# A change to a kernel

A Trainium2 kernel in raw Bass. Each change is traced through the code before it is run; then its result is given, and at the end why.

## The inputs

From the reference program:

~~~python
D_MODEL = 2048
BATCH = 1
SEQ = 256
DEPTH = 1
D_RNN = 2048
RNN_BLOCKS = 16
RNN_BLOCK_W = D_RNN // RNN_BLOCKS
CONV_W = 4
LRU_C = 8.0
HEAD_DIM = 128
HEADS_PER_GROUP = 8
DILATED_GROUPS = ((128, 1), (512, 4), (2048, 16))
N_GROUPS = len(DILATED_GROUPS)
N_ATTN_HEADS = N_GROUPS * HEADS_PER_GROUP
D_QKV = N_ATTN_HEADS * HEAD_DIM
D_ATTN_OUT = HEADS_PER_GROUP * HEAD_DIM
ATTN_BLOCK = 128
ROPE_THETA = 500000.0
ROT_DIM = HEAD_DIM // 4
NORM_EPS = 1e-6
SPLIT_SIZES = (D_RNN, D_RNN, D_QKV, D_QKV, D_QKV, D_ATTN_OUT, D_MODEL, D_MODEL)
D_IN_TOTAL = 2 * D_RNN + 3 * D_QKV + D_ATTN_OUT + 2 * D_MODEL
DEPTH_2 = 2
CHUNK = 64
Q_BLOCK = 128
EPS = 1e-6
N_BRANCH = 3
BRANCH_WIDTH = D_MODEL // 2
A_NOPE = 128
A_ROPE = 64
A_V = 128
A_HEADS = BRANCH_WIDTH // A_V
A_Q_RANK = D_MODEL // 4
A_KV_RANK = D_MODEL // 8
A_ROPE_THETA = 10000.0
B_DK = 64
B_DV = 128
B_HEADS = BRANCH_WIDTH // B_DV
B_ROT = B_DK // 4
B_ROPE_THETA = 500000.0
C_DH = 128
C_LEFT_CHUNKS = 8
def setup_inputs(seed=0):
    out = dict(first_inputs(seed))
    for name, value in second_inputs(seed + 1).items():
        if name != "x":
            out[name + "_2"] = value
    return out
def setup_inputs(seed=0):
    import zlib
    import numpy as np
    out = dict(_drawn_inputs(seed))
    spreads = {}
    factors = {'b_rg': 8.0,
     'b_ig': 8.0,
     'ln_post_g': 3.62,
     'g_pre_2': 6.128,
     'a_g_cq_2': 8.0,
     'a_g_ckv_2': 8.0,
     'a_g_q_2': 8.0,
     'a_g_k_2': 8.0,
     'b_g_q_2': 8.0,
     'b_g_k_2': 8.0,
     'b_lam_2': 3.01,
     'b_g_sub_2': 8.0,
     'c_g_q_2': 8.0,
     'c_g_k_2': 8.0,
     'c_rel_bias_2': 6.784}
    for name, (base, spread) in spreads.items():
        noise = np.random.default_rng([zlib.crc32(name.encode()), seed]).standard_normal(out[name].shape)
        drawn = base * np.exp(spread * noise) if base else spread * noise
        out[name] = jnp.asarray(drawn.astype(out[name].dtype))
    for name, factor in factors.items():
        out[name] = (out[name] * factor).astype(out[name].dtype)
    return out
~~~

## The kernel

This version passes the check below. Parts that the changes do not touch are left out, as marked.

~~~python
from contextlib import ExitStack
import numpy as np
import concourse.bass as bass
from concourse import mybir
F32 = mybir.dt.float32
F32R = mybir.dt.float32r
ALU = mybir.AluOpType
ACT = mybir.ActivationFunctionType
AX = mybir.AxisListType
P = 128
S = 256
D = 2048
NT = D // P
UC = 2048
CH = 256
NCH = D // CH
# ... lines 17 to 20 left out
RNN_X, RNN_G, QKV, D_QKV = 0, 2048, 4096, 3072
# ... lines 22 to 25 left out
A_CQ, A_CKV, A_KR, A_Z = 0, 512, 768, 832
# ... lines 27 to 32 left out
V_PRE, V_CW, V_CB, V_BR, V_BI, V_LAM, V_POST, N_V1 = 0, 16, 80, 96, 112, 128, 144, 160
W_PRE, W_CQ, W_CKV, W_AQN, W_AQR, W_AKN, W_AKR = 0, 16, 20, 22, 23, 24, 25
# ... lines 35 to 41 left out
        first, _, last = word[len(what):].partition("-")
# ... lines 43 to 71 left out
U_RX, U_RG, U_GR, U_YR, U_P1 = 0, 16, 32, 48, 64
C_RX, C_RG, C_GR, C_YR, C_P1 = 0, 8, 16, 24, 32
U_YA = U_P1 + PAIRS * units("1")
C_YA = C_P1 + PAIRS * CHUNKS["1"]
U_WO, C_WO = U_YA + 8, C_YA + 8
U_L, C_L = U_WO + 16, C_WO + 8
# ... lines 78 to 84 left out
        LU[_n], LC[_n] = LU_BR[_k] + 8, LC_BR[_k] + 8
LU_WO, LC_WO = LU_BR["C"] + 8, LC_BR["C"] + 8
LU_N, LC_N = LU_WO + 16, LC_WO + 8
# ... lines 88 to 94 stand in the diff
        self.eng, self.sem, self.base, self.n = eng, sem, 0, 0
    def done(self, ins):
        ins.then_inc(self.sem, 1)
        self.n += 1
        self.eng.wait_ge(self.sem, self.base + self.n)
# ... lines 100 to 107 left out
def build(nc, xT, w_in, w_gate, w_rnn, w_att, w_o, w_in2, w_uq, w_ukv, w_br, w_out2,
          vec1, vec2, blam, consts, tabs, bias_c, outT):
    ctx = ExitStack()
    with ctx:
        def sb(name, cols, dt=F32):
            return ctx.enter_context(nc.sbuf_tensor(name, [P, cols], dt))
        def sem(name):
            return ctx.enter_context(nc.semaphore(name))
        raw = sb("raw", 2 * UC)
# ... lines 117 to 125 left out
        v1 = sb("v1", N_V1)
# ... lines 127 to 131 left out
        hl4 = hl[:, :].rearrange("p (s h n) -> p s h n", s=2, h=2)
        h3 = hT[:, :].rearrange("p (t n) -> p t n", n=512)
        u3 = uT[:, :].rearrange("p (t n) -> p t n", n=512)
        x3 = xres[:, :].rearrange("p (t n) -> p t n", n=S)
        m3 = mix[:, :].rearrange("p (t n) -> p t n", n=S)
        g3 = gat[:, :].rearrange("p (t n) -> p t n", n=S)
# ... lines 138 to 140 left out
        quarters = [slice(4 * q, 4 * q + 4) for q in range(4)]
# ... lines 142 to 152 left out
        sq_sum, sq_new, scale = nt3[:, 0:2, :], nt3[:, 2:4, :], nt3[:, 8, :]
# ... lines 154 to 165 left out
        raw_landed = [[sem(f"raw_landed{j}{h}") for h in range(2)] for j in range(2)]
        x_landed = [sem(f"x_landed{q}") for q in range(4)]
        vec_landed, cst_landed, tab_landed, rw_landed, lam_landed, out_stored = (
            sem(n) for n in ("vec_landed", "cst_landed", "tab_landed", "rw_landed", "lam_landed", "out_stored"))
        hi_done, lo_done, half_done = sem("hi_done"), sem("lo_done"), sem("half_done")
        corr_copied, evac_done = sem("corr_copied"), sem("evac_done")
        bank_done, bank_copied, bank_stored = sem("bank_done"), sem("bank_copied"), sem("bank_stored")
# ... lines 173 to 180 stand in the diff
        sp_exp, sp_done, sp_y = sem("sp_exp"), sem("sp_done"), sem("sp_y")
        g_sig = sem("g_sig")
        z_sig, sq_hi, sq_ready, ones_ready, norm_done, r_ready, normed, rot_done, qk_ready = (
            sem(n) for n in ("z_sig", "sq_hi", "sq_ready", "ones_ready", "norm_done", "r_ready", "normed", "rot_done", "qk_ready"))
        scores_done, max_ready, exp_done, probs_ready, tr_done, pt_ready, pv_done = (
            sem(n) for n in ("scores_done", "max_ready", "exp_done", "probs_ready", "tr_done", "pt_ready",
                             "pv_done"))
        o_ready, o_hi, u_ready = sem("o_ready"), sem("o_hi"), sem("u_ready")
# ... lines 189 to 195 left out
        block = ctx.enter_context(nc.Block())
# ... lines 197 to 242 left out
        def _(sp):
            def load(u, j, src, n=UC, apart=None, halves=(0, 1)):
                k, half = src.shape[0] // (2 * P), src.shape[0] // 2
                for h in halves:
                    sp.wait_ge(lo_done, 2 * u + h + 1)
                    a = j % 2 * UC + h * (apart or n // 2)
                    sp.dma_start(raw[:, a:a + n // 2].rearrange("p (k n) -> p k n", k=k),
                                 src[half * h:half * h + half, :].rearrange("(k p) n -> p k n", p=P))\
                        .then_inc(raw_landed[j % 2][h], 16)
            def wide(u, j, w, col, k0=0):
                load(u, j, w[bass.ds(k0, 1024), bass.ds(col, CH)])
            def product(w, col, u0, first=0, end=NCH):
# ... lines 255 to 260 stand in the diff
                        wide(u0 + 2 * i + j, j, w, (2 * i + j) * CH)
            def rnn_weights(h):
                if h:
                    sp.wait_ge(rc_mm, 8)
                for j in range(2):
                    sp.dma_start(x3[:, 8 + 4 * j:12 + 4 * j, :].rearrange("p t n -> p (t n)"),
# ... lines 267 to 278 stand in the diff
            rnn_weights(1)
            product(w_in, RNN_G, U_RG, 6)
            product(w_in, G_RNN, U_GR)
            product(w_rnn, 0, U_YR)
            sp.dma_start(tab[:, :], tabs[0]).then_inc(tab_landed, 16)
# ... lines 284 to 296 left out
            def layer_vectors(l):
                sp.wait_ge(u_ready, 2 * (PAIRS + 12 * l))
                sp.dma_start(v2[:, :], vec2[l * P:l * P + P, :]).then_inc(vec_landed, 16)
                sp.dma_start(nt3[:, 9, :], blam[l * P:l * P + P, :]).then_inc(lam_landed, 16)
            layer_vectors(0)
            product(w_o, 0, U_WO)
            for l in range(2):
                ul = U_L + l * LU_N
                def wide2(u, j, col, k0):
                    load(u, j, w_in2[bass.ds(l * D + k0, 1024), bass.ds(col, CH)])
# ... lines 307 to 312 stand in the diff
                                .rearrange("p h (k n) -> p h k n", n=P)
                            for h in range(2):
                                sp.wait_ge(lo_done, 2 * (ul + 2 * c + j) + h + 1)
                                for e, landed in enumerate((raw_landed[j][h], kr_landed[j][h])):
# ... lines 317 to 368 left out
        def _(pe):
            def mm(out, lhsT, rhs, start, stop):
                return nc.tensor.matmul(out, lhsT, rhs, start=start, stop=stop, skip_group_check=True)
            def split_view(j, n):
                return [hl4[:, j % 2, h, :].rearrange("p (k n) -> p k n", n=n) if UC % n == 0 else
                        hl4[:, j % 2, h, 0:UC // n * n].rearrange("p (k n) -> p k n", n=n) for h in range(2)]
            def feature_major(b, subs, wh, wl, op, ks, start, stop, base):
                for n, k in enumerate(ks):
                    for s in range(subs):
                        mm(pg3[:, b + s, :], wh[:, k - base, s * P:s * P + P], op[:, k, :], start and n == 0, False)
                    for s in range(subs):
                        ins = mm(pg3[:, b + s, S:], wl[:, k - base, s * P:s * P + P], op[:, k, 0:S], False,
                                 stop and n == len(ks) - 1)
                return ins
            def token_major(b, hiw, both, op, ks, start, stop, base):
                for n, k in enumerate(ks):
                    for s in range(2):
                        mm(pg3[:, b + s, :], op[:, k, s * P:s * P + P], both[:, k - base], start and n == 0, False)
                    for s in range(2):
                        ins = mm(pg3[:, b + s, S:], op[:, k, S + s * P:S + s * P + P], hiw[:, k - base], False,
                                 stop and n == len(ks) - 1)
                return ins
            def apart_view(j, n):
# ... lines 392 to 398 stand in the diff
                wh, wl = split_view(j, CH)
                if form == "r":
                    wh, wl = (w.rearrange("p h (k n) -> p h k n", n=P) for w in apart_view(j, 512))
                for h in halves:
                    pe.wait_ge(lo_done, 2 * u + h + 5)
                    if first and h == 0 and c is not None:
# ... lines 405 to 416 stand in the diff
                            ins = feature_major(b, subs, wh[:, h], wl[:, h], op, ks, begin, end, base + 4 * h)
                        elif form == "t":
                            ins = token_major(b, wh, both_view(j, CH), op, ks, begin, end, base)
                        else:
                            ins = feature_major(b, subs, wh, wl, op, ks, begin, end, base)
                    ins.then_inc(half_done, 1)
            def product(u0, c0, op, ready, by_bank=False):
                chunks = NCH // 2 - by_bank
                with pe.Fori(0, chunks) as i:
                    for j in range(2):
                        for k in range(2):
                            unit(u0 + 4 * i + 2 * j + k, k, c0 + 2 * i + j, j, op, k == 0, k == 1,
                                 ready=(lambda ks: ready(ks[0] // 4)) if j == 0 else None)
                if by_bank:
                    for c in (NCH - 2, NCH - 1):
                        unit(u0 + 2 * c, 0, c0 + c, c, op, True, False)
                        if c < NCH - 1:
                            unit(u0 + 2 * c + 1, 1, c0 + c, c, op, False, True)
                    last_unit_by_bank(u0 + 2 * NCH - 1, op)
            def last_unit_by_bank(u, op):
                wh, wl = split_view(1, CH)
                pe.wait_ge(lo_done, 2 * u + 6)
                for s in range(2):
                    col = slice(s * P, s * P + P)
# ... lines 441 to 446 left out
            def h_split(n):
                return lambda q: pe.wait_ge(h_ready, 4 * n + q + 1)
            def half_product(u0, c0, count):
                with pe.Fori(0, NCH // 2) as i:
                    for j in range(2):
                        unit(u0 + 2 * i + j, j, c0 + 2 * i + j, j, u3, True, True, form="k",
                             ready=lambda ks: pe.wait_ge(u_ready, count - 7 + ks[-1]))
            def post_sum():
# ... lines 455 to 457 left out
                for t in range(2):
                    pe.wait_ge(n_last, t + 1)
                    ins = nc.tensor.matmul(pa3[:, 3, 0:S], ones, sq_new[:, t, :], start=False, stop=t == 1)
                ins.then_inc(n_mean, 1)
# ... lines 462 to 469 stand in the diff
                for k in range(4):
                    t = 4 * (q % 2) + k
                    if q:
                        pe.wait_ge(rc_sig, 4 * q + k - 3)
                    for j in range(2):
                        w = xres[:, (8 + 4 * j) * S:(12 + 4 * j) * S]
# ... lines 476 to 489 stand in the diff
                for _, q in rec_pe[c]:
                    recurrence_gates(q)
            product(U_YR, C_YR, u3, lambda q: pe.wait_ge(ru_ready, 1 + q))
# ... lines 493 to 577 left out
            def pair(kind, l, p, u, c, bank=0):
# ... lines 579 to 583 left out
                for what, j in EVENTS[kind]:
# ... lines 585 to 601 left out
                    elif what in "uh":
                        n, halves = (j, (0, 1)) if what == "u" else (j // 2, (j % 2,))
# ... lines 604 to 634 left out
                pair("1", 0, p, U_P1 + p * units("1"), C_P1 + p * CHUNKS["1"])
            half_product(U_YA, C_YA, 2 * PAIRS)
            product(U_WO, C_WO, h3, lambda q: pe.wait_ge(mix_ready, 1 + q), by_bank=True)
# ... lines 638 to 644 stand in the diff
                            nc.tensor.matmul(pa3[:, 0, 0:S], ones, m3[:, 6 + t, :], start=t == 0, stop=t == 3)
                        for t in range(2):
                            nc.tensor.matmul(pa3[:, 0, S:], ones, m3[:, 10 + t, :], start=t == 0, stop=t == 1,
                                             skip_group_check=True)
                        nc.tensor.matmul(pa3[:, 1, 0:S], blk, m3[:, 12, :], start=True, stop=True).then_inc(a_sum, 1)
                    for j in range(2):
# ... lines 651 to 661 stand in the diff
                for kind in "ABC":
                    turns = 2 if kind == "A" else 1
                    with pe.Fori(0, PAIRS // turns) as i:
# ... lines 665 to 668 left out
                product(ul + LU_WO, cl_ + LC_WO, h3, lambda q: pe.wait_ge(mix_ready, 4 * l + 5 + q),
                        by_bank=l == 1)
        @block.scalar
        def _(act):
            steps = Steps(act, act_steps)
            def hi(u0, j, halves=(0, 1), n=UC // 2):
                landed = 8 * u0 + 16 * (j // 2 + 1)
                for h in halves:
                    if not (isinstance(u0, int) and u0 + j < 2):
                        act.wait_ge(half_done, 2 * (u0 + j) + h - 3)
                    act.wait_ge(raw_landed[j % 2][h], landed)
# ... lines 680 to 687 stand in the diff
                    .then_inc(corr_copied, 1 + skipped)
            def copy_corr_by_bank(u_last, c, n):
                act.wait_ge(bank_done, n + 1)
                act.wait_ge(evac_done, c + 1)
                nc.scalar.activation(cr[:, 1, 0, :], pg3[:, 2, S:], ACT.Copy).then_inc(bank_copied, 1)
                act.wait_ge(half_done, 2 * u_last + 2)
                nc.scalar.activation(cr[:, 1, 1, :], pg3[:, 3, S:], ACT.Copy).then_inc(corr_copied, 1)
            def product(u0, c0, gates=None):
                with act.Fori(0, NCH // 2) as i:
                    if gates is not None:
                        gate_sigmoid(i, c0, gates)
                    for j in range(2):
                        hi(u0 + 4 * i, 2 * j + 2)
                        copy_corr(u0 + 4 * i + 2 * j + 1, c0 + 2 * i + j, j)
                        hi(u0 + 4 * i, 2 * j + 3)
# ... lines 703 to 721 left out
            def squares(out, q):
                nc.scalar.activation(out[:, quarters[q], :], x3[:, quarters[q], :], ACT.Square).then_inc(n_sq, 1)
            def norm_scale(n):
                act.wait_ge(n_mean, n + 1)
                rsqrt(scale, pa3[:, 3, 0:S], 1.0 / D, n_rs)
            def split_h(n, src, parts):
                for q in parts:
                    act.wait_ge(n_val, 4 * n + q + 1)
                    nc.scalar.activation(h3[:, quarters[q], 0:S], src[:, quarters[q], :], ACT.Copy).then_inc(n_hi, 1)
            def gained(out, x, gain, tiles):
                for t in tiles:
                    ins = nc.scalar.activation(out[:, t, 0:S], x[:, t, :], ACT.Identity, scale=gain[:, t:t + 1])
                return ins
# ... lines 735 to 740 left out
            def recurrence(step, q):
# ... lines 742 to 780 left out
                elif step == "gs":
                    act.wait_ge(evac_done, C_RG + 2 * q + 2 + 2)
                    act.wait_ge(rc_scan, q // 2 + 2)
                    nc.scalar.activation(rec_gate[q], g3[:, quarters[q], :], ACT.Sigmoid).then_inc(rc_gs, 1)
                elif step == "split":
                    act.wait_ge(rc_val, q + 1)
# ... lines 787 to 807 stand in the diff
            for c in range(2 * NCH):
                hi(U_RG + 2 * c, 2)
                copy_corr(U_RG + 2 * c + 1, C_RG + c, c)
                hi(U_RG + 2 * c, 3)
# ... lines 812 to 816 left out
            def exponentials(kind, e, hd):
                nmax, lsum, _ = head_stats(kind, e)
# ... lines 819 to 831 left out
            def pair(kind, l, p, u, c, bank=0):
                pi = pi_of(kind, l, p)
                ends = chunk_of_unit(kind)
                for what, j in ACT_EVENTS[kind]:
                    hd = 2 * pi + j
                    if kind == "A" and what in "uh":
                        n, halves = (j, (0, 1)) if what == "u" else (j // 2, (j % 2,))
# ... lines 839 to 847 left out
                    elif what in "uh":
                        n, halves = (j, (0, 1)) if what == "u" else (j // 2, (j % 2,))
# ... lines 850 to 894 left out
            for c in range(NCH):
                hi(U_WO + 2 * c, 2)
                if c < NCH - 1:
                    copy_corr(U_WO + 2 * c + 1, C_WO + c, c)
                    hi(U_WO + 2 * c, 3)
                    act.wait_ge(evac_done, C_WO + c + 3)
                    gained(m3, g3, post, tiles_of(c)).then_inc(y_scaled, 1)
            copy_corr_by_bank(U_WO + 2 * NCH - 1, C_WO + NCH - 1, 0)
            hi(U_L, 1, (0,))
# ... lines 904 to 931 stand in the diff
                        act.wait_ge(evac_done, cl_ + 4 + 2)
                        nc.scalar.activation(m3[:, 6:12, :], m3[:, 0:6, :], ACT.Square)
                        nc.scalar.activation(m3[:, 12, :], kr, ACT.Square).then_inc(a_sq, 1)
# ... lines 935 to 969 left out
        def _(dve):
            steps = Steps(dve, dve_steps)
            tt, stt = nc.vector.tensor_tensor, nc.vector.scalar_tensor_tensor
            def lo(u0, j, halves=(0, 1), n=UC // 2):
                for h in halves:
                    dve.wait_ge(hi_done, 2 * (u0 + j) + h + 1)
                    a = h * UC // 2
                    tt(hl4[:, j % 2, 1, a:a + n], raw[:, bass.ds(j % 2 * UC + a, n)],
                       hl4[:, j % 2, 0, a:a + n].bitcast(F32), ALU.subtract).then_inc(lo_done, 1)
# ... lines 979 to 990 left out
            def product(u0, c0, dest):
                with dve.Fori(0, NCH // 2) as i:
                    for j in range(2):
                        lo(u0 + 4 * i, 2 * j + 2)
                        store(c0 + 2 * i + j, j, dest[:, bass.ds(4 * i + 2 * j, 2), :])
                        lo(u0 + 4 * i, 2 * j + 3)
# ... lines 997 to 1015 left out
            def mixed_half_product(u0, c0, gates, splits):
                def mix_lo(i):
                    dve.wait_ge(mix_hi, splits + i + 1)
                    tiles = slice(4 * i, 4 * i + 4)
# ... lines 1020 to 1035 left out
            def gained_lo(gain, tiles, n):
                dve.wait_ge(hp_hi, n)
                for t in tiles:
                    ins = stt(u3[:, t, S:], x3[:, t, :], gain[:, t:t + 1], u3[:, t, 0:S].bitcast(F32),
                              ALU.mult, ALU.subtract)
                ins.then_inc(hp_ready, 1)
            def normed_tiles(out, gain, q):
                for t in range(4 * q, 4 * q + 4):
                    ins = stt(out[:, t, :], x3[:, t, :], gain[:, t:t + 1], scale, ALU.mult, ALU.mult)
                ins.then_inc(n_val, 1)
            def h_lo(h, src, q):
# ... lines 1047 to 1061 stand in the diff
            def over(table, n):
                return table.unsqueeze(1).broadcast_to([table.shape[0], n, S])
            def decay():
                la = v1[:, V_LAM:V_LAM + 16]
# ... lines 1066 to 1082 left out
            def convolution(q):
                _, _, xc, mq = rec(q)
# ... lines 1085 to 1093 left out
            def recurrence(step, q):
# ... lines 1095 to 1117 left out
                else:
                    dve.wait_ge(rc_hi, q + 1)
                    uq = u3[:, quarters[q], :]
                    tt(uq[:, :, S:], mq, uq[:, :, 0:S].bitcast(F32), ALU.subtract).then_inc(ru_ready, 1)
            nc.vector.memset(eps, EPS).then_inc(lo_done, 4)
            nc.vector.memset(lam2, 0.0).then_inc(evac_done, 2)
# ... lines 1124 to 1150 stand in the diff
            for c in range(2 * NCH):
                lo(U_RG + 2 * c, 2)
                if c in (NCH, NCH + 2):
# ... lines 1154 to 1177 left out
            def maxima(kind, e, hd):
# ... lines 1179 to 1186 left out
                nmax, _, _ = head_stats(kind, e)
# ... lines 1188 to 1318 left out
            pre = v2[:, W_PRE:W_PRE + NT]
# ... lines 1320 to 1328 left out
            last = C_WO + NCH - 1
            dve.wait_ge(n_sum, PRE_SUMS[0] + NCH)
            steps.done(join_bank(last, 0, g3[:, NT - 2, :], 0))
            tt(sq_new[:, 0, :], g3[:, NT - 2, :], g3[:, NT - 2, :], ALU.mult).then_inc(n_last, 1)
# ... lines 1333 to 1350 stand in the diff
                prod = nt3[:, 3, 0:128].rearrange("p (a n) -> p a n", a=2)
                steps.done(tt(prod, lv[:, :, 0, :], lv[:, :, 1, :], ALU.mult))
                nc.vector.tensor_reduce(lam2, prod, AX.X, ALU.add).then_inc(lam_prod, 1)
            def lambda_value(l):
                dve.wait_ge(lam_exp, l + 1)
                steps.done(tt(lam, lam2[:, 0:1], lam2[:, 1:2], ALU.subtract))
# ... lines 1357 to 1372 stand in the diff
                        scaled_store(cl_ + c, c, out, n)
                    else:
# ... lines 1375 to 1385 stand in the diff
                        lambda_value(l)
                    if c == 5:
# ... lines 1388 to 1408 left out
                for c in range(NCH):
                    last = c == NCH - 1
# ... lines 1411 to 1417 stand in the diff
                        tt(xt[:, 0, :], xt[:, 0, :], t[:, 0, :], ALU.add).then_inc(bank_stored, 1)
                        steps.done(join_bank(co + c, 1, t[:, 1, :]))
                        tt(xt[:, 1, :], xt[:, 1, :], t[:, 1, :], ALU.add).then_inc(evac_done, 1)
                        continue
                    steps.done(join(co + c, c, t))
# ... lines 1423 to 1429 stand in the diff
                    if not last:
                        lo(uo + 2 * c, 3)
# ... lines 1432 to 1437 stand in the diff
    q = np.arange(S)[:, None]
    k = np.arange(S)[None, :]
    out = np.zeros((3, P, N_TAB), np.float32)
# ... lines 1441 to 1463 left out
def kernel(**inputs):
# ... lines 1465 to 1467 left out
    def tiles(v):
# ... lines 1469 to 1473 left out
        tiles(a[n][0]) for n in ("conv_b", "b_rg", "b_ig", "lru_lambda", "ln_post_g")], axis=1)
# ... lines 1475 to 1511 left out
~~~

## The check

Each version is built for the chip and then run in the instruction-level simulator with its race detector on. The run must end, and the outputs must be finite and agree with the reference within bounds. A version can fail by a data race, a semaphore race, a deadlock, NaN or inf, wrong values, a read of memory that it has not written, or a refusal by the build. The simulator fills memory that was never written with NaN and refuses most reads of bytes that still belong to an earlier tile.

## Change 1, to the kernel above

~~~diff
--- before.py
+++ after.py
@@ -88,7 +88,12 @@
 PI = {"A": 0, "B": 1, "C": 2}
 RAW_CHUNKS, RAW_HEAD = 5, 6
 PRE_SUMS = [1, 2 + NCH, 4 + 2 * NCH]
-FIRST_TILES = [range(0, 2), range(2, 4), range(4, 8), range(8, 12), range(12, 16)]
+RX_TILES = [range(0, 2), range(2, 4), range(4, 8), range(8, 12), range(12, 16)]
+FIRST_TILES = [range(0, 1), range(1, 2)] + [range(t, t + 2) for t in range(2, 16, 2)]
+ON_POOL = [3, 4, 7, 8]
+PAIR_TILES = [range(t, t + 2) for t in range(0, 16, 2)]
+RAW_TILES = [RX_TILES, FIRST_TILES, PAIR_TILES]
+RAW_BASE = [0, len(RX_TILES), len(RX_TILES) + len(FIRST_TILES)]
 G_YR, G_YA, G_L, G_N = 0, NCH, 2 * NCH, 3 * NCH
 class Steps:
     def __init__(self, eng, sem):
@@ -173,8 +178,9 @@
         act_steps, dve_steps = sem("act_steps"), sem("dve_steps")
         n_sq, n_sum, n_mean, n_rs, n_val, n_hi, h_ready = (
             sem(n) for n in ("n_sq", "n_sum", "n_mean", "n_rs", "n_val", "n_hi", "h_ready"))
-        x_ready, n_last, y_scaled, hp_hi, hp_ready = (
-            sem(n) for n in ("x_ready", "n_last", "y_scaled", "hp_hi", "hp_ready"))
+        x_ready, x_pool, x_mult, n_last, y_scaled, hp_hi, hp_ready = (
+            sem(n) for n in ("x_ready", "x_pool", "x_mult", "n_last", "y_scaled", "hp_hi", "hp_ready"))
+        first_landed, first_hi, first_lo, n_part = sem("first_landed"), sem("first_hi"), sem("first_lo"), sem("n_part")
         rc_tap, rc_conv, rc_mm, rc_sig, rc_a2, rc_e, rc_root, rc_ix, rc_scan, rc_gs, rc_val, rc_hi, ru_ready = (
             sem(n) for n in ("rc_tap", "rc_conv", "rc_mm", "rc_sig", "rc_a2", "rc_e", "rc_root", "rc_ix", "rc_scan",
                              "rc_gs", "rc_val", "rc_hi", "ru_ready"))
@@ -255,6 +261,12 @@
                 with sp.Fori(first, end) as i:
                     for j in range(2):
                         wide(u0 + 2 * i + j, j, w, col + i * CH, 1024 * j)
+            def opening_half(u0, q, h, w, col, k0):
+                sp.wait_ge(lo_done, 2 * (u0 + q) + h + 1)
+                a = q % 2 * UC + h * UC // 2
+                sp.dma_start(raw[:, a:a + UC // 2].rearrange("p (k n) -> p k n", n=CH),
+                             w[k0 + 512 * q:k0 + 512 * q + 512, col + h * CH:col + h * CH + CH]
+                             .rearrange("(k p) n -> p k n", p=P)).then_inc(raw_landed[q % 2][h], 16)
             def half_product(w, u0):
                 with sp.Fori(0, NCH // 2) as i:
                     for j in range(2):
@@ -267,12 +279,18 @@
                                  w_gate[j, :, 1024 * h:1024 * h + 1024]).then_inc(rw_landed, 16)
             sp.dma_start(v1[:, :], vec1).then_inc(vec_landed, 16)
             x_in = xT.rearrange("(t p) n -> p t n", p=P)
-            for q in range(4):
-                j, h = q // 2, q % 2
+            for n in range(2):
+                sp.dma_start(x3[:, 2 * n:2 * n + 2, :], x_in[:, 2 * n:2 * n + 2, :]).then_inc(x_landed[0], 16)
+                sp.dma_start(raw[:, 512 * n:512 * n + 512].rearrange("p (k n) -> p k n", k=2),
+                             w_in[S * n:S * n + S, RNN_X:RNN_X + CH].rearrange("(k p) n -> p k n", p=P))\
+                    .then_inc((first_landed, raw_landed[0][0])[n], 16)
+            opening_half(U_RX, 0, 1, w_in, RNN_X, 0)
+            for q in range(1, 4):
                 sp.dma_start(x3[:, quarters[q], :], x_in[:, quarters[q], :]).then_inc(x_landed[q], 16)
-                load(U_RX + j, j, w_in[1024 * j:1024 * j + 1024, RNN_X:RNN_X + CH], halves=(h,))
+                for h in range(2):
+                    opening_half(U_RX, q, h, w_in, RNN_X, 0)
             sp.dma_start(cst[:, :], consts).then_inc(cst_landed, 16)
-            product(w_in, RNN_X, U_RX, 1)
+            product(w_in, RNN_X, U_RX, 2)
             sp.wait_ge(h_ready, 4)
             rnn_weights(0)
             product(w_in, RNN_G, U_RG, 0, 6)
@@ -307,6 +325,10 @@
                 cols = [A_CQ, A_CQ + CH, A_CKV, A_KR] + [A_Z + CH * j for j in range(4)]
                 for c, col in enumerate(cols):
                     for j in range(2):
+                        if l == 0 and c < 2:
+                            for h in range(2):
+                                opening_half(ul, 2 * c + j, h, w_in2, A_CQ, 0)
+                            continue
                         if c == 3:
                             src = w_in2[bass.ds(l * D + 1024 * j, 1024), bass.ds(col, 64)]
                             dst = raw[:, j * UC:j * UC + UC].rearrange("p (h n) -> p h n", h=2)[:, :, 0:512]\
@@ -392,7 +414,26 @@
                 return [hl4[:, j % 2, h, :].rearrange("p (s n) -> p s n", s=2)[:, :, 0:n] for h in range(2)]
             def both_view(j, n):
                 return hl4[:, j % 2, :, :].rearrange("p h (k n) -> p k h n", n=n)
-            def unit(u, j, c, cj, op, first, last, form="f", subs=2, ready=None, halves=(0, 1), early=None):
+            def opening(u0, c0, tiles_ready, first_parts, weights_parts=None, summed=None):
+                for q in range(4):
+                    wh, wl = split_view(q % 2, CH)
+                    for h in range(2):
+                        if weights_parts is None or (q, h) != (0, 0):
+                            pe.wait_ge(lo_done, 2 * (u0 + q) + h + 5)
+                        if q == 0:
+                            pe.wait_ge(evac_done, c0 + h + 1)
+                        parts = [range(4 * q, 4 * q + 2), range(4 * q + 2, 4 * q + 4)] if q or h else first_parts
+                        for n, ks in enumerate(parts):
+                            if weights_parts is not None and (q, h) == (0, 0):
+                                pe.wait_ge(*weights_parts[n])
+                            if h == 0:
+                                tiles_ready(ks)
+                            ins = feature_major(2 * h, 2, wh, wl, u3, ks, q == 0 and n == 0, q == 3 and n == len(parts) - 1,
+                                                4 * q - 4 * h)
+                        ins.then_inc(half_done, 1)
+                        if summed is not None and (q, h) == (3, 0):
+                            summed()
+            def unit(u, j, c, cj, op, first, last, form="f", subs=2, ready=None, halves=(0, 1)):
                 base = 0 if first else 8
                 if form == "k":
                     base, first, last = 0, True, True
@@ -405,12 +446,8 @@
                         pe.wait_ge(evac_done, c + 1)
                     start, stop = first and h == 0, last and h == 1
                     parts = [range(base + 4 * h, base + 4 * h + 4)] if form != "k" or h == 0 else [(4, 5), (6, 7)]
-                    if early is not None and h == 0:
-                        parts = [(0, 1), (2, 3)]
                     for n, ks in enumerate(parts):
-                        if early is not None and h == 0 and n == 0:
-                            pe.wait_ge(hp_ready, early)
-                        elif ready is not None:
+                        if ready is not None:
                             ready(ks)
                         b, begin, end = 2 * (cj % 2), start and n == 0, stop and n == len(parts) - 1
                         if form == "r":
@@ -462,8 +499,8 @@
             def pre_sum(k):
                 pe.wait_ge(n_sum, PRE_SUMS[k])
                 nc.tensor.matmul(pa3[:, 3, 0:S], ones, sq_new[:, 0, :], start=True, stop=True).then_inc(n_mean, 1)
-            def raw_ready(first):
-                return lambda ks: pe.wait_ge(hp_ready, first[ks[0] // 4])
+            def raw_ready(n):
+                return lambda ks: pe.wait_ge(hp_ready, RAW_BASE[n] + 1 + [ks[-1] in t for t in RAW_TILES[n]].index(True))
             def recurrence_gates(q):
                 pe.wait_ge(rc_conv, q + 1)
                 pe.wait_ge(rw_landed, 32 * (q // 2 + 1))
@@ -476,14 +513,14 @@
                         ins = nc.tensor.matmul(pa3[:, k, j * S:j * S + S], w[:, t * P:t * P + P], x3[:, t, :],
                                                start=True, stop=True, skip_group_check=True)
                     ins.then_inc(rc_mm, 1)
-            for c in range(NCH):
+            def first_sum():
+                pe.wait_ge(cst_landed, 16)
+                pre_sum(0)
+            opening(U_RX, C_RX, raw_ready(0), RX_TILES[0:2], [(first_lo, 1), (lo_done, 2 * U_RX + 5)], first_sum)
+            for c in range(2, NCH):
                 for j in range(2):
                     unit(U_RX + 2 * c + j, j, C_RX + c, c, u3 if c < RAW_CHUNKS else h3, j == 0, j == 1,
-                         ready=raw_ready([1, 2, 3, 4]) if c == 0 else
-                         (lambda ks: h_split(0)(ks[0] // 4)) if c == RAW_CHUNKS else None)
-                    if (c, j) == (1, 0):
-                        pe.wait_ge(cst_landed, 16)
-                        pre_sum(0)
+                         ready=(lambda ks: h_split(0)(ks[0] // 4)) if c == RAW_CHUNKS else None)
             for c in range(2 * NCH):
                 for j in range(2):
                     unit(U_RG + 2 * c + j, j, C_RG + c, c, h3, j == 0, j == 1)
@@ -638,7 +675,9 @@
             post_sum()
             for l in range(2):
                 ul, cl_ = U_L + l * LU_N, C_L + l * LC_N
-                for c in range(8):
+                if l == 0:
+                    opening(ul, cl_, raw_ready(1), FIRST_TILES[0:3], None, lambda: pre_sum(1))
+                for c in range(2 - 2 * l, 8):
                     if c == 6:
                         pe.wait_ge(a_sq, l + 1)
                         for t in range(4):
@@ -651,11 +690,10 @@
                         for halves in ((0,), (1,)):
                             unit(ul + 2 * c + j, j, cl_ + c, c, u3 if c < RAW_HEAD else h3, j == 0, j == 1,
                                  "r" if c == 3 else "f", subs=1 if c == 3 else 2,
-                                 ready=raw_ready([[6, 7, 8, 9], [11, 13, 15, 17]][l]) if c == 0 else
-                                 (lambda ks: h_split(1 + l)(ks[0] // 4)) if c == RAW_HEAD else None, halves=halves,
-                                 early=5 if c == 0 and l == 0 and j == 0 else None)
-                            if (c, j, halves[0]) == ((1, 0, 1), (0, 1, 0))[l]:
-                                pre_sum(1 + l)
+                                 ready=raw_ready(2) if c == 0 else
+                                 (lambda ks: h_split(1 + l)(ks[0] // 4)) if c == RAW_HEAD else None, halves=halves)
+                            if (l, c, j, halves[0]) == (1, 0, 1, 0):
+                                pre_sum(2)
                 pe.wait_ge(a_val, l + 1)
                 pe.wait_ge(tab_landed, 16 * (1 + 6 * l + 1))
                 nc.tensor.matmul(pa3[:, 2, 0:S], tab[:, T_R:T_R + P], kr, start=True, stop=True).then_inc(a_rot, 1)
@@ -680,8 +718,8 @@
                     a = h * UC // 2
                     nc.scalar.activation(hl4[:, j % 2, 0, a:a + n], raw[:, bass.ds(j % 2 * UC + a, n)], ACT.Copy)\
                         .then_inc(hi_done, 1)
-            def copy_corr(u_last, c, cj, n=2, skipped=0):
-                act.wait_ge(half_done, 2 * u_last + 2)
+            def copy_corr(u_last, c, cj, n=2, skipped=0, halves=2):
+                act.wait_ge(half_done, 2 * u_last + halves)
                 act.wait_ge(evac_done, c + 1)
                 b = 2 * (cj % 2)
                 nc.scalar.activation(cr[:, cj % 2, 0:n, :], pg3[:, b:b + n, S:], ACT.Copy)\
@@ -787,21 +825,34 @@
                     nc.scalar.activation(u3[:, quarters[q], 0:S], mq, ACT.Copy).then_inc(rc_hi, 1)
             exp_table()
             act.wait_ge(vec_landed, 16)
-            for q in range(4):
-                act.wait_ge(x_landed[q], 16)
-                gained(u3, x3, v1[:, V_PRE:V_PRE + NT], range(4 * q, 4 * q + 4)).then_inc(hp_hi, 1)
-                hi(U_RX, q // 2, (q % 2,))
-            for c in range(NCH):
+            def opening_end(u0, c0, n):
+                hi(u0, 4, (0,))
+                copy_corr(u0 + 3, c0, 0, halves=1)
+                norm_scale(n)
+                hi(u0, 4, (1,))
+                copy_corr(u0 + 3, c0 + 1, 1)
+                hi(u0, 5)
+            for n, tiles in enumerate(RX_TILES):
+                act.wait_ge(x_landed[max(n - 1, 0)], 32 if n == 1 else 16)
+                gained(u3, x3, v1[:, V_PRE:V_PRE + NT], tiles).then_inc(hp_hi, 1)
+                if n == 0:
+                    act.wait_ge(first_landed, 16)
+                    nc.scalar.activation(hl4[:, 0, 0, 0:512], raw[:, 0:512], ACT.Copy).then_inc(first_hi, 1)
+                elif n == 1:
+                    act.wait_ge(raw_landed[0][0], 16)
+                    nc.scalar.activation(hl4[:, 0, 0, 512:1024], raw[:, 512:1024], ACT.Copy).then_inc(hi_done, 1)
+                    hi(U_RX, 0, (1,))
+                else:
+                    hi(U_RX, n - 1)
+                if n:
+                    squares(g3, n - 1)
+            opening_end(U_RX, C_RX, 0)
+            for c in range(2, NCH):
                 hi(U_RX + 2 * c, 2)
-                if c == 0:
-                    for q in range(4):
-                        squares(g3, q)
-                if c == 1:
-                    norm_scale(0)
                 copy_corr(U_RX + 2 * c + 1, C_RX + c, c)
                 hi(U_RX + 2 * c, 3)
-                if c in (2, 3):
-                    split_h(0, g3, (2 * c - 4, 2 * c - 3))
+                if c in (2, 3, 4):
+                    split_h(0, g3, {2: (0,), 3: (1, 2), 4: (3,)}[c])
                 if c == 6:
                     act.wait_ge(sp_y, 1)
                     nc.scalar.activation(sp_t[2], sp_t[1], ACT.Exp, scale=-1.0).then_inc(sp_exp, 1)
@@ -904,28 +955,44 @@
             act.wait_ge(evac_done, C_WO + NCH + 2)
             gained(m3, g3, post, tiles_of(NCH - 1)).then_inc(y_scaled, 1)
             norm_scale(1)
-            hi(U_L, 1, (1,))
             act.wait_ge(vec_landed, 32)
             pre = v2[:, W_PRE:W_PRE + NT]
             for n, tiles in enumerate(FIRST_TILES):
-                act.wait_ge(x_ready, n + 1)
+                if n in ON_POOL:
+                    act.wait_ge(x_pool, ON_POOL.index(n) + 1)
+                else:
+                    act.wait_ge(x_ready, n + 1 - sum(k < n for k in ON_POOL))
                 gained(u3, x3, pre, tiles).then_inc(hp_hi, 1)
-                if n:
-                    squares(m3, n - 1)
+                if n == 3:
+                    hi(U_L, 1, (1,))
+                elif n == 4:
+                    hi(U_L, 2)
+                    squares(m3, 0)
+                elif n == 6:
+                    squares(m3, 1)
+                    hi(U_L, 3, (0,))
+            hi(U_L, 3, (1,))
+            squares(m3, 2)
+            squares(m3, 3)
             for l in range(2):
                 ul, cl_ = U_L + l * LU_N, C_L + l * LC_N
-                for c in range(8):
+                if l == 0:
+                    opening_end(ul, cl_, 2)
+                    split_h(1, g3, (0, 1))
+                for c in range(2 - 2 * l, 8):
                     for j in range(2):
                         if c == 2:
                             for h in range(2):
                                 act.wait_ge(kr_landed[j][h], 16 * l + 16)
                         hi(ul, 2 * c + j + 2, n=512 if c == 2 else UC // 2)
                         if j == 0:
-                            if c == 1 - l:
-                                norm_scale(2 + l)
+                            if c == 0:
+                                norm_scale(3)
                             copy_corr(ul + 2 * c + 1, cl_ + c, c, 1 if c == 3 else 2)
-                    if c in (1, 2):
-                        split_h(1 + l, g3, (2 * c - 2, 2 * c - 1))
+                    if l == 0 and c == 2:
+                        split_h(1, g3, (2, 3))
+                    if l == 1 and c in (1, 2):
+                        split_h(2, g3, (2 * c - 2, 2 * c - 1))
                     if c == 3:
                         act.wait_ge(lam_prod, l + 1)
                         nc.scalar.activation(lam2, lam2, ACT.Exp).then_inc(lam_exp, 1)
@@ -1047,15 +1114,19 @@
                 dve.wait_ge(n_hi, 4 * h + q + 1)
                 hq = h3[:, quarters[q], :]
                 tt(hq[:, :, S:], src[:, quarters[q], :], hq[:, :, 0:S].bitcast(F32), ALU.subtract).then_inc(h_ready, 1)
-            def sum_squares(k, sq, u):
-                for q in range(1, 4):
-                    dve.wait_ge(n_sq, 4 * k + q + 1)
-                    steps.done(tt(sq[:, quarters[0], :], sq[:, quarters[0], :], sq[:, quarters[q], :], ALU.add))
-                lo(u, 3, (0,))
+            def sum_quarter(k, sq, q, to=0):
+                dve.wait_ge(n_sq, 4 * k + q + 1)
+                steps.done(tt(sq[:, quarters[to], :], sq[:, quarters[to], :], sq[:, quarters[q], :], ALU.add))
+            def sum_rest(sq):
                 steps.done(tt(sq_new, sq[:, 0:2, :], sq[:, 2:4, :], ALU.add))
                 tt(sq_new[:, 0, :], sq_new[:, 0, :], sq_new[:, 1, :], ALU.add).then_inc(n_sum, 1)
-                lo(u, 3, (1,))
-                lo(u, 4)
+            def opening_end(u0, c0, n, out):
+                lo(u0, 4, (0,))
+                dve.wait_ge(n_rs, n)
+                scaled_store(c0, 0, out[:, 0:2, :])
+                lo(u0, 4, (1,))
+                scaled_store(c0 + 1, 1, out[:, 2:4, :])
+                lo(u0, 5)
             def scaled_store(c, cj, out, n=2):
                 steps.done(join(c, cj, out, n))
                 tt(out, out, over(scale, n), ALU.mult).then_inc(evac_done, 1)
@@ -1124,27 +1195,36 @@
             nc.vector.memset(lam, 0.0)
             dve.wait_ge(vec_landed, 16)
             pre1 = v1[:, V_PRE:V_PRE + NT]
-            for q in range(4):
-                gained_lo(pre1, range(4 * q, 4 * q + 4), q + 1)
-                lo(U_RX, q // 2, (q % 2,))
-            for c in range(NCH):
-                if c != 1:
-                    lo(U_RX + 2 * c, 2)
-                if c == 0:
-                    sum_squares(0, g3, U_RX)
-                    dve.wait_ge(n_rs, 1)
+            for n, tiles in enumerate(RX_TILES):
+                gained_lo(pre1, tiles, n + 1)
+                if n == 0:
+                    dve.wait_ge(first_hi, 1)
+                    tt(hl4[:, 0, 1, 0:512], raw[:, 0:512], hl4[:, 0, 0, 0:512].bitcast(F32), ALU.subtract).then_inc(first_lo, 1)
+                elif n == 1:
+                    dve.wait_ge(hi_done, 1)
+                    tt(hl4[:, 0, 1, 512:1024], raw[:, 512:1024], hl4[:, 0, 0, 512:1024].bitcast(F32), ALU.subtract)\
+                        .then_inc(lo_done, 1)
+                    lo(U_RX, 0, (1,))
+                else:
+                    lo(U_RX, n - 1)
+                    sum_quarter(0, g3, n - 1)
+            sum_rest(g3)
+            opening_end(U_RX, C_RX, 1, m3)
+            for q in range(2):
+                normed_tiles(g3, pre1, q)
+            for c in range(2, NCH):
+                lo(U_RX + 2 * c, 2)
                 out = m3[:, 2 * c:2 * c + 2, :]
                 if c < RAW_CHUNKS:
                     scaled_store(C_RX + c, c, out)
                 else:
                     store(C_RX + c, c, out)
-                if c:
-                    lo(U_RX + 2 * c, 3)
-                if c in (0, 1):
-                    for q in (2 * c, 2 * c + 1):
+                lo(U_RX + 2 * c, 3)
+                if c == 2:
+                    for q in range(2, 4):
                         normed_tiles(g3, pre1, q)
-                if c in (2, 3):
-                    for q in (2 * c - 4, 2 * c - 3):
+                if c in (2, 3, 4):
+                    for q in {2: (0,), 3: (1, 2), 4: (3,)}[c]:
                         h_lo(0, g3, q)
                 if c == 6:
                     decay()
@@ -1333,18 +1413,40 @@
             join_bank(last, 1, g3[:, NT - 1, :]).then_inc(evac_done, 1)
             dve.wait_ge(evac_done, last + 3)
             tt(sq_new[:, 1, :], g3[:, NT - 1, :], g3[:, NT - 1, :], ALU.mult).then_inc(n_last, 1)
-            lo(U_L, 1)
+            lo(U_L, 1, (0,))
             dve.wait_ge(n_rs, 2)
-            dve.wait_ge(x_landed[0], 32)
+            dve.wait_ge(x_landed[0], 48)
             dve.wait_ge(vec_landed, 32)
             dve.wait_ge(y_scaled, NCH)
-            for n, tiles in enumerate(FIRST_TILES):
-                k = slice(tiles[0], tiles[-1] + 1)
-                steps.done(tt(m3[:, k, :], m3[:, k, :], over(scale, len(tiles)), ALU.mult))
+            def new_x(n):
+                k = slice(FIRST_TILES[n][0], FIRST_TILES[n][-1] + 1)
+                steps.done(tt(m3[:, k, :], m3[:, k, :], over(scale, k.stop - k.start), ALU.mult))
                 tt(x3[:, k, :], x3[:, k, :], m3[:, k, :], ALU.add).then_inc(x_ready, 1)
-                if n:
-                    gained_lo(pre, FIRST_TILES[n - 1], 4 + n)
-            gained_lo(pre, FIRST_TILES[-1], 4 + len(FIRST_TILES))
+            def first_lo_of(n):
+                gained_lo(pre, FIRST_TILES[n], RAW_BASE[1] + 1 + n)
+            new_x(0)
+            steps.done(tt(m3[:, 1:2, :], m3[:, 1:2, :], over(scale, 1), ALU.mult))
+            first_lo_of(0)
+            tt(x3[:, 1:2, :], x3[:, 1:2, :], m3[:, 1:2, :], ALU.add).then_inc(x_ready, 1)
+            new_x(2)
+            for n in (1, 2, 3):
+                first_lo_of(n)
+            lo(U_L, 1, (1,))
+            first_lo_of(4)
+            new_x(5)
+            new_x(6)
+            lo(U_L, 2, (0,))
+            first_lo_of(5)
+            first_lo_of(6)
+            lo(U_L, 2, (1,))
+            lo(U_L, 3, (0,))
+            first_lo_of(7)
+            first_lo_of(8)
+            lo(U_L, 3, (1,))
+            sum_quarter(1, m3, 3, 2)
+            dve.wait_ge(n_part, 1)
+            steps.done(tt(m3[:, quarters[0], :], m3[:, quarters[0], :], m3[:, quarters[2], :], ALU.add))
+            sum_rest(m3)
             def lambda_sums(l):
                 dve.wait_ge(lam_landed, 16 * (l + 1))
                 lv = nt3[:, 9, :].rearrange("p (a b n) -> p a b n", a=2, b=2)
@@ -1357,16 +1459,16 @@
                 steps.done(tt(lam, lam, v2[:, W_LI:W_LI + 1], ALU.add))
             for l in range(2):
                 ul, cl_ = U_L + l * LU_N, C_L + l * LC_N
-                for c in range(8):
+                if l == 0:
+                    opening_end(ul, cl_, 3, m3)
+                    for q in range(2):
+                        normed_tiles(g3, pre, q)
+                for c in range(2 - 2 * l, 8):
                     short = 512 if c == 2 else UC // 2
-                    if c != 1 or l == 1:
-                        lo(ul, 2 * c + 2, n=short)
+                    lo(ul, 2 * c + 2, n=short)
                     if c == 0:
-                        if l == 0:
-                            sum_squares(1, m3, ul)
-                        else:
-                            lo(ul, 3)
-                        dve.wait_ge(n_rs, 3 + l)
+                        lo(ul, 3)
+                        dve.wait_ge(n_rs, 4)
                     n = 1 if c == 3 else 2
                     out = m3[:, 2 * c:2 * c + 2, :] if c < 3 else kr.unsqueeze(1) if c == 3 else z3[:, 2 * c - 8:2 * c - 6, :]
                     if c < RAW_HEAD:
@@ -1375,11 +1477,11 @@
                         store(cl_ + c, c, out, n)
                     if c:
                         lo(ul, 2 * c + 3, n=short)
-                    if c in (0, 1):
-                        for q in (2 * c, 2 * c + 1):
+                    if l == 0 and c == 2 or l == 1 and c < 2:
+                        for q in (2, 3) if l == 0 else (2 * c, 2 * c + 1):
                             normed_tiles(g3, pre, q)
-                    if 1 <= c <= 4:
-                        h_lo(1 + l, g3, c - 1)
+                    if l == 0 and 2 <= c <= 5 or l == 1 and 1 <= c <= 4:
+                        h_lo(1 + l, g3, c - 2 + l)
                     if c == 2:
                         lambda_sums(l)
                     elif c == 4:
@@ -1411,7 +1513,7 @@
                     if l == 0 or not last:
                         lo(uo + 2 * c, 2)
                     if l == 0 and c:
-                        gained_lo(pre, range(2 * c - 2, 2 * c), 9 + c)
+                        gained_lo(pre, PAIR_TILES[c - 1], RAW_BASE[2] + c)
                     t, xt = cr[:, c % 2, :, :], x3[:, 2 * c:2 * c + 2, :]
                     if l == 1 and last:
                         steps.done(join_bank(co + c, 0, t[:, 0, :], 1))
@@ -1423,7 +1525,7 @@
                     tt(xt, xt, t, ALU.add).then_inc(evac_done, 1)
                     if l == 0 and last:
                         lo(uo + 2 * c, 3)
-                        gained_lo(pre, range(2 * c, 2 * c + 2), 10 + c)
+                        gained_lo(pre, PAIR_TILES[c], RAW_BASE[2] + 1 + c)
                     if l == 0:
                         steps.done(chunk_squares(co + c, xt))
                         add_squares(PRE_SUMS[1] + 1 + c)
@@ -1432,6 +1534,19 @@
                 if l == 0:
                     dve.wait_ge(n_sum, PRE_SUMS[2] - 1)
                     tt(sq_new[:, 0, :], sq_sum[:, 0, :], sq_sum[:, 1, :], ALU.add).then_inc(n_sum, 1)
+        @block.gpsimd
+        def _(pool):
+            tt = nc.gpsimd.tensor_tensor
+            pool.wait_ge(n_rs, 2)
+            pool.wait_ge(x_landed[0], 48)
+            pool.wait_ge(y_scaled, NCH)
+            for n, g in enumerate(ON_POOL):
+                k = slice(FIRST_TILES[g][0], FIRST_TILES[g][-1] + 1)
+                tt(m3[:, k, :], m3[:, k, :], scale.unsqueeze(1).broadcast_to([P, 2, S]), ALU.mult).then_inc(x_mult, 1)
+                pool.wait_ge(x_mult, n + 1)
+                tt(x3[:, k, :], x3[:, k, :], m3[:, k, :], ALU.add).then_inc(x_pool, 1)
+            pool.wait_ge(n_sq, 6)
+            tt(m3[:, quarters[0], :], m3[:, quarters[0], :], m3[:, quarters[1], :], ALU.add).then_inc(n_part, 1)
 ACT_PAIR_STEPS = {"A": 2, "B": 4, "C": 2}
 def tables():
     pos = np.arange(S, dtype=np.float32)
~~~

### Trace

1. The hunks in order.
- Constants: RX_TILES has 5 groups, FIRST_TILES 9, PAIR_TILES 8. RAW_BASE is [0, 5, 14], and ON_POOL is [3, 4, 7, 8].
- Semaphores: x_pool, x_mult, first_landed, first_hi, first_lo and n_part are new.
- SP: `opening_half` loads 512 rows of one 256-column chunk. The first x quarter and first raw half are each split in two. `product` starts at 2. Layer 0 of w_in2 opens the same way.
- PE: `opening` interleaves two chunks (pg3 banks 0-1 and 2-3). `early` goes, `raw_ready` is indexed by table, and the pre_sum calls move.
- ACT: `copy_corr` gains `halves`. Both openings, squares and split_h are reordered.
- DVE: `sum_quarter`, `sum_rest` and `opening_end` are new. The x update is split, with x_landed[0] now awaited at 48.
- GpSimd: four x groups in m3/x3, then one add of squares in m3.

2. Weight layout. For q=0, h=1, `a = q % 2 * UC + h * UC // 2` = 1024, and 4 row tiles by 256 columns fill 1024 words. PE uses `4 * q - 4 * h` as base: q=0, h=0 reads positions 0-3, and q=0, h=1 reads positions 4-7. At q=3, h=1 the base is 8, so k=12..15 reads 4-7. Rows `k0 + 512 * q` end at 2048. The two split DMAs fill raw 0:512 and 512:1024 with row tiles 0-1 and 2-3. This closes.

3. Opening counts. lo_done starts at 4. The first part of (0,0) waits first_lo 1, and the second waits lo_done 5. (0,1) waits 6, and (3,1) waits 2*3+1+5=12, which is four plus eight halves. ACT reuses hl for q=2, h=0 at half_done 2*2-3=1, after (0,0), and for q=3, h=1 at 4. SP overwrites raw slot 0 for q=2 at lo_done 5, after the DVE operations for both pieces; DVE's first_hi and hi_done waits order ACT's reads before that. No overwrite appears.

4. Does the interleaved chunk copy PSUM early? PE issues (3,0), increments half_done to 7, then sums and works on (3,1). `copy_corr(u0 + 3, c0, 0, halves=1)` waits 7 and reads banks 0-1, while (3,1) writes banks 2-3. The second copy waits 8. `pe.wait_ge(evac_done, c0 + h + 1)` requires 1 and 2 at the start, given by the memset's increment of 2. This closes.

5. Operand readiness. hp_ready is 1..5 for RX. For ks=(2,3), `raw_ready(0)` gives index 1, so the wait is 2. FIRST starts at 5: ks=(0,) waits 6, (1,) waits 7, (2,3) waits 8, (14,15) waits 14. DVE calls `first_lo_of` in order 0 to 8, giving 6..14. PAIR uses 15..22, matching `RAW_BASE[2] + c` for c=1..7, then `+ 1 + c` = 22. These counts close.

6. Input arrival at the start. SP executes, without a wait between the trips:
`sp.dma_start(x3[:, 2 * n:2 * n + 2, :], x_in[:, 2 * n:2 * n + 2, :]).then_inc(x_landed[0], 16)` for n=0 and n=1. Between them stands only the DMA that increments first_landed. SP does not await first_landed or x_landed, so both x DMAs can be in flight.
ACT runs `act.wait_ge(x_landed[max(n - 1, 0)], 32 if n == 1 else 16)`. At n=0 this is x_landed[0] >= 16, followed by `gained` reading x3 tiles 0 and 1. At n=1 it is 32.

7. Does queue order make the 16 mean the first DMA? In its DMA page the Trainium skill says that each engine adds its own share on completion, that completion is not FIFO per issuing engine, and that two DMAs in flight sharing a semaphore can fill an earlier wait. A schedule such as 10 increments from n=0 and 6 from n=1 meets 16 while part of x3[:, 0:2] has not landed. The strongly ordered write orders only writes of its own SDMA engine, not the other engines. ACT's `gained` is then unordered with the first DMA's write.

8. Could another wait cover it? Before ACT n=0 only vec_landed 16 is awaited, which concerns v1. SP's following DMAs need lo_done 1 or 2, met by the memset, so SP does not hold the second x DMA for ACT. first_landed is awaited after `gained`. Nothing closes the question. The weight pieces in the same loop do have separate semaphores, first_landed and raw_landed[0][0], so those waits are unambiguous. The fault is confined to x_landed[0] at 16.

9. Later total. The reload of x adds 16, making 48. Both DVE and GpSimd wait 48, a full total, so it is sound in itself. The reload's issuing line is left out.

10. GpSimd groups. They cover tiles 4-5, 6-7, 12-13 and 14-15, and touch SBUF only. Each product goes to m3, x_mult is awaited at n+1, then x3 is added and x_pool incremented. ACT waits x_pool 1, 2, 3, 4 for groups 3, 4, 7, 8, and x_ready 1, 2, 3, 4, 5 for groups 0, 1, 2, 5, 6. DVE increments x_ready exactly five times, in that order. DVE's read of pool tiles follows hp_hi, which follows ACT's x_pool wait. This closes.

11. Squares in m3. squares(m3, 0) comes after group 4 and x_ready 3, so DVE's reads of m3 0-3 are finished. squares(m3, 1) comes after x_pool 2. Quarters 2 and 3 come after group 8. GpSimd waits n_sq 6 (four from the first norm plus two) and adds quarter 1 into 0. DVE adds 3 into 2 after n_sq 8, waits n_part, then combines. scale is rewritten only after that sum, thus after GpSimd's reads. This closes.

12. Is there a cycle at U_L? ACT hi(U_L, 2) needs half_done 2*U_L+1 and +2, that is (0,0) and (0,1) on PE. Those need FIRST groups 0-2, whose lows DVE issues before its lo(U_L, 1, (1,)). ACT hi(U_L, 3, (0,)) needs (1,0), with groups 3 and 4 available before new_x(5). hi(U_L, 3, (1,)) needs (1,1), whose lo is already issued. PE reaches (3,0) and pre_sum(1) once DVE has summed. DVE's sums need only ACT squares placed before opening_end. No cycle appears in the printed lines.

13. Weighing. Layout, banks, readiness counts and the GpSimd path hold. The outstanding fault is in the first instructions: ACT waits for 16 on x_landed[0] while two DMAs, each adding 16, may both be running. It exists from the structure of the code regardless of which DMA usually lands first. The expected report is that this wait can be met by different increments; the unordered read of x3 is its consequence. The forecast is a semaphore race, met before everything else.

Verdict before the run: it fails with a semaphore race (chance of passing: 10 in 100).

### Result

The version failed with a semaphore race.

~~~text
SemaphoreRace: Activation (I-11788) waits for semaphore $104 x_landed0 >= 16, which can be met by SP (I-53) (incremented it to 16) and also by SP (I-55) (incremented it to 32): on hardware the wait may pass after either.
~~~

## Trying a fix

Steps 6 to 8 found it: Activation (I-11788) is the `gained` wait at n=0 on $104, and SP (I-53) and SP (I-55) are its two x loads. The first load needs its own semaphore, which returns the later total from 48 to 32.

~~~diff
--- before.py
+++ after.py
@@ -182,4 +182,5 @@
             sem(n) for n in ("x_ready", "x_pool", "x_mult", "n_last", "y_scaled", "hp_hi", "hp_ready"))
         first_landed, first_hi, first_lo, n_part = sem("first_landed"), sem("first_hi"), sem("first_lo"), sem("n_part")
+        x_first = sem("x_first")
         rc_tap, rc_conv, rc_mm, rc_sig, rc_a2, rc_e, rc_root, rc_ix, rc_scan, rc_gs, rc_val, rc_hi, ru_ready = (
             sem(n) for n in ("rc_tap", "rc_conv", "rc_mm", "rc_sig", "rc_a2", "rc_e", "rc_root", "rc_ix", "rc_scan",
@@ -281,5 +282,6 @@
             x_in = xT.rearrange("(t p) n -> p t n", p=P)
             for n in range(2):
-                sp.dma_start(x3[:, 2 * n:2 * n + 2, :], x_in[:, 2 * n:2 * n + 2, :]).then_inc(x_landed[0], 16)
+                sp.dma_start(x3[:, 2 * n:2 * n + 2, :], x_in[:, 2 * n:2 * n + 2, :])\
+                    .then_inc((x_first, x_landed[0])[n], 16)
                 sp.dma_start(raw[:, 512 * n:512 * n + 512].rearrange("p (k n) -> p k n", k=2),
                              w_in[S * n:S * n + S, RNN_X:RNN_X + CH].rearrange("(k p) n -> p k n", p=P))\
@@ -834,5 +836,5 @@
                 hi(u0, 5)
             for n, tiles in enumerate(RX_TILES):
-                act.wait_ge(x_landed[max(n - 1, 0)], 32 if n == 1 else 16)
+                act.wait_ge(x_landed[n - 1] if n else x_first, 16)
                 gained(u3, x3, v1[:, V_PRE:V_PRE + NT], tiles).then_inc(hp_hi, 1)
                 if n == 0:
@@ -1416,5 +1418,5 @@
             lo(U_L, 1, (0,))
             dve.wait_ge(n_rs, 2)
-            dve.wait_ge(x_landed[0], 48)
+            dve.wait_ge(x_landed[0], 32)
             dve.wait_ge(vec_landed, 32)
             dve.wait_ge(y_scaled, NCH)
@@ -1539,5 +1541,5 @@
             tt = nc.gpsimd.tensor_tensor
             pool.wait_ge(n_rs, 2)
-            pool.wait_ge(x_landed[0], 48)
+            pool.wait_ge(x_landed[0], 32)
             pool.wait_ge(y_scaled, NCH)
             for n, g in enumerate(ON_POOL):
~~~

Each opening x load now has one semaphore and one full wait: `x_first` for tiles 0 and 1, `x_landed[0]` for tiles 2 and 3. The reload brings `x_landed[0]` to 32, as before the change, and both waits for it follow. The patch costs one more semaphore. The remaining risk is a second fault in the reordered openings or the GpSimd groups that the early stop hid; the printed counts there close, so a pass is likely. Chance of passing: 80 in 100.

The patched version passed the check.

The run confirms that separate semaphores for the two opening x loads close the fault; the patched version was not run on a chip. The patch cures it: both loads may still be in flight together, and only one semaphore is added. The lowered DVE and GpSimd waits were not tested alone. The forecast's total of 32 rests on the reload, whose line is left out.

## Why change 1 failed

A wait below the full total of two DMAs in flight on one semaphore names neither of them. The rule is the one that step 7 takes from the DMA page. Before change 1 a single load of the quarter, and so a single increment of 16, stood behind ACT's first wait on `x_landed[0]`. A chip would be exposed as well: the page reports stale partitions from this pattern on trn2.

The trace in hindsight. The forecast was right. Steps 6 and 7 decided it. One side remark in step 8 is false: "SP's following DMAs need lo_done 1 or 2". The first `opening_half` after the loop waits 2, and those of q=1 wait 3 and 4; the memset's 4 meets these, but not the 5 to 8 that those of q=2 and q=3 wait for. The second x load precedes them all, so the argument stands. Step 12's "DVE's sums need only ACT squares" is too narrow: DVE also waits `n_part` from GpSimd, whose last add waits `n_sq` 6, which ACT reaches before `opening_end`, so no cycle follows. That step's "PE reaches (3,0) and pre_sum(1) once DVE has summed" is false for (3,0): its weights and tiles are ready before DVE's sum, and only `pre_sum(1)` waits for `n_sum`. Step 8 also passes over `exp_table()`, whose body is left out, and step 9 rests on the left-out reload. The patched version, with the GpSimd groups, squares and U_L order of steps 10 to 12 unchanged, passed, which settles those doubts for the simulator only.

To carry over. When a change splits one load into several DMAs on the same semaphore, check every wait below their full total: unless every DMA that the wait does not count is ordered after that wait, or after the increments that it counts, the wait needs a semaphore of its own or must ask for the full total.
